# A change to a kernel

A Trainium2 kernel in raw Bass. Each change is traced through the code before it is run; then its result is given, and at the end why.

## The inputs

From the reference program:

~~~python
D_MODEL = 1024
BATCH = 1
SEQ = 2048
DEPTH = 1
D_MIX = D_MODEL
D_POOL = D_MIX // 2
D_SGU = D_MIX - D_POOL
POOL_WINDOWS = (2, 4, 8, 16)
N_POOL_GROUPS = len(POOL_WINDOWS)
POOL_GROUP = D_POOL // N_POOL_GROUPS
N_SGU_HEADS = 4
SGU_HEAD = D_SGU // N_SGU_HEADS
CHUNK = 128
SPLITS = (D_POOL, 2 * D_POOL, 2 * D_POOL + D_SGU, 2 * D_POOL + 2 * D_SGU)
D_IN_PROJ = 2 * D_POOL + 3 * D_SGU
DEEPNORM_ALPHA = (2.0 * DEPTH) ** 0.25
DEEPNORM_BETA = (8.0 * DEPTH) ** -0.25
LN_EPS = 1e-5
kernel_name = "hybrid_pool_sgu_deepnorm_adaln"
_drawn_inputs = setup_inputs
def setup_inputs(seed: int = 0) -> dict:
    key = jax.random.key(seed)
    ks = jax.random.split(key, 16)
    f32 = jnp.float32
    x = jax.random.normal(ks[0], (BATCH, SEQ, D_MODEL), f32)
    c = jax.random.normal(ks[1], (BATCH, D_MODEL), f32)
    w_ada = jax.random.normal(ks[2], (DEPTH, D_MODEL, 3 * D_MODEL), f32) * (0.5 * D_MODEL ** -0.5)
    b_ada = jax.random.normal(ks[3], (DEPTH, 3 * D_MODEL), f32) * 0.02
    w_in = jax.random.normal(ks[4], (DEPTH, D_MODEL, D_IN_PROJ), f32) * D_MODEL ** -0.5
    w_pool = jax.random.normal(ks[5], (DEPTH, N_POOL_GROUPS, POOL_GROUP, POOL_GROUP), f32) * POOL_GROUP ** -0.5
    pool_scale = 1.0 + 0.1 * jax.random.normal(ks[6], (DEPTH, D_POOL), f32)
    sgu_ln_g = 1.0 + 0.1 * jax.random.normal(ks[7], (DEPTH, N_SGU_HEADS, SGU_HEAD), f32)
    sgu_ln_b = 0.02 * jax.random.normal(ks[8], (DEPTH, N_SGU_HEADS, SGU_HEAD), f32)
    w_sgu = jax.random.normal(ks[9], (DEPTH, N_SGU_HEADS, CHUNK, CHUNK), f32) * CHUNK ** -0.5
    b_sgu = 1.0 + 0.1 * jax.random.normal(ks[10], (DEPTH, N_SGU_HEADS, CHUNK), f32)
    w_out = jax.random.normal(ks[11], (DEPTH, D_MIX, D_MODEL), f32) * (D_MIX ** -0.5 * DEEPNORM_BETA)
    ln_g = 1.0 + 0.1 * jax.random.normal(ks[12], (DEPTH, D_MODEL), f32)
    ln_b = 0.02 * jax.random.normal(ks[13], (DEPTH, D_MODEL), f32)
    return {"x": x, "c": c, "w_ada": w_ada, "b_ada": b_ada, "w_in": w_in,
            "w_pool": w_pool, "pool_scale": pool_scale, "sgu_ln_g": sgu_ln_g,
            "sgu_ln_b": sgu_ln_b, "w_sgu": w_sgu, "b_sgu": b_sgu, "w_out": w_out,
            "ln_g": ln_g, "ln_b": ln_b}
def setup_inputs(seed=0):
    import zlib
    import numpy as np
    out = dict(_drawn_inputs(seed))
    spreads = {}
    factors = {'b_ada': 8.0,
     'pool_scale': 8.0,
     'sgu_ln_g': 8.0,
     'sgu_ln_b': 64.0,
     'b_sgu': 8.0,
     'ln_b': 2.772}
    for name, (base, spread) in spreads.items():
        noise = np.random.default_rng([zlib.crc32(name.encode()), seed]).standard_normal(out[name].shape)
        drawn = base * np.exp(spread * noise) if base else spread * noise
        out[name] = __import__('jax').numpy.asarray(drawn.astype(out[name].dtype))
    for name, factor in factors.items():
        out[name] = (out[name] * factor).astype(out[name].dtype)
    return out
~~~

## The kernel

This version passes the check below. Parts that the changes do not touch are left out, as marked.

~~~python
from contextlib import ExitStack
import concourse.bass as bass
from concourse import mybir
ALU = mybir.AluOpType
ACT = mybir.ActivationFunctionType
F32 = mybir.dt.float32
F32R = mybir.dt.float32r
P = 128
T = 512
TILES = T // P
G = 4
WINDOWS = (2, 4, 8, 16)
HALO = 16
EPS = 1e-5
V_UNITS = 4
IN_UNITS = V_UNITS + 4 * G
OUT_UNITS = 8
UNITS = IN_UNITS + OUT_UNITS
FAST = (1, 2)
PRODUCTS = 7
FAST_UNITS = IN_UNITS + 2 * PRODUCTS
PARTS = ((0, 0, 0, 0), (0, 1, 1, 0), (1, 2, 2, 0), (1, 3, 3, 0), (2, 4, 0, 0), (2, 5, 1, 0), (3, 6, 2, 1), (3, 7, 3, 1),
# ... lines 23 to 28 stand in the diff
MOD_COLS = 16
SGU_AFTER = (8, 10, 14, 17)
# ... lines 31 to 35 left out
EARLY = (0, 4, 5, 6, 1, 2, 3, 7)
EARLY_CHANNEL = (4, 5, 6)
EARLY_LANDING = {0: 2, 4: 0, 5: 1, 6: 3, 1: 2, 2: 0, 3: 1, 7: 3}
FIRST_LOOP = 8
XA_UNITS = tuple(V_UNITS + 4 * g for g in range(G))
FOLD_AFTER = {6: 1, 8: 2, 10: 3}
XA_ALONE = (12, 16)
# ... lines 43 to 47 left out
QUARTER = 256
# ... lines 49 to 63 left out
class Steps:
    def __init__(self, sem, per_chunk):
        self.sem, self.per_chunk, self.n = sem, per_chunk, per_chunk
    def begin(self, chunk):
        assert self.n == self.per_chunk
        self.chunk, self.n = chunk, 0
    def then(self, eng, instruction):
        self.n += 1
        instruction.then_inc(self.sem, 1)
        eng.wait_ge(self.sem, self.chunk * self.per_chunk + self.n)
def hybrid_layer(nc, x, x_channels, w_units, mod_units, vectors, b_gate, ln_g, ln_b, b_sgu, w_pool, w_sgu, out):
    D = x.shape[1]
    KT = D // P
    HALF = D // 2
# ... lines 78 to 84 left out
    out_units = nc.dram_tensor("out_units", [PRODUCTS, 2, P, D], F32).ap()
    xa_units = nc.dram_tensor("xa_units", [G, P, D], F32).ap()
    with ExitStack() as ctx:
        def sb(name, shape, dt=F32):
            return ctx.enter_context(nc.sbuf_tensor(name, shape, dt))
        def sem(name):
            return ctx.enter_context(nc.semaphore(name))
        hH, hL = sb("h_high", [P, KT, T], F32R), sb("h_low", [P, KT, T], F32R)
        yH, yL = sb("y_high", [P, KT, T], F32R), sb("y_low", [P, KT, T], F32R)
        wF = sb("w_float", [P, F_SLOTS, 1024])
        wH, wL = sb("w_high", [P, S_SLOTS, 1024], F32R), sb("w_low", [P, S_SLOTS, 1024], F32R)
        xn = sb("x_norm", [P, TILES, D])
        z = sb("z", [P, TILES, D])
        lngB, lnbB, gateB = sb("ln_g_rows", [P, D]), sb("ln_b_rows", [P, D]), sb("gate_rows", [P, D])
        gv = sb("v_gelu", [P, TILES, T])
        wS, mS = sb("w_spare", [P, 1024]), sb("mod_spare", [P, 2, 1024])
        meanB, rstdB = sb("x_mean_rows", [P, T])[:, :], sb("x_rstd_rows", [P, T])[:, :]
        wt = sb("w_sgu_turned", [P, G * P])
        wpF = sb("w_pool", [P, G * P])
# ... lines 104 to 112 left out
        mixed = sb("mixed", [P, T])
# ... lines 114 to 130 left out
        aH, aL = sb("ys_high", [P, G, T // 2], F32R), sb("ys_low", [P, G, T // 2], F32R)
        macc = gv
        lastH, lastL = [t[:, :, :].rearrange("p k t -> p (k t)").rearrange("p (s n) -> p s n", n=1024)
                        for t in (hH, hL)]
        lst = sb("last_stats", [P, 4, 6])
# ... lines 136 to 147 stand in the diff
        z_stored = [sem(f"z_stored{j}") for j in range(TILES)]
        vec_landed, small_landed, rows_landed = sem("vec_landed"), sem("small_landed"), sem("rows_landed")
        wsgu_landed, bgate_landed = sem("wsgu_landed"), sem("b_gate_landed")
        const_ready, ident_zero, mask_ready = sem("const_ready"), sem("ident_zero"), sem("mask_ready")
        x_rstd, v_rstd, z_rstd = sem("x_rstd_ready"), sem("v_rstd_ready"), sem("z_rstd_ready")
        w_high, w_low = sem("w_high_ready"), sem("w_low_ready")
        unit_done = sem("unit_done")
        low_stored = [sem(f"w_low_stored{i}") for i in range(S_SLOTS)]
        v_low_stored = sem("v_w_low_stored")
        low_landed = [sem(f"w_low_landed{i}") for i in range(S_SLOTS)]
        vec_turned, vec_ready = sem("vec_turned"), sem("vec_ready")
        c_tanh, c_ready = sem("c_tanh_ready"), sem("c_ready")
        mod_multiplied, mod_used = sem("mod_unit_used_by_tensor"), sem("mod_unit_used_by_vector")
# ... lines 161 to 166 left out
        xa_landed = [sem(f"xa_landed{i}") for i in range(len(XA_ALONE))]
        xa_stored, pool_landed = sem("xa_stored"), sem("w_pool_landed")
        gate_summed, gate_ready = sem("gate_summed"), sem("gate_ready")
# ... lines 170 to 181 left out
        sgu_done = sem("sgu_product_done")
        yp_ready, yp_high, yp_low = sem("yp_ready"), sem("yp_high_ready"), sem("yp_low_ready")
        ys_summed, ys_mixed, ys_ready = sem("sgu_summed"), sem("sgu_mixed"), sem("ys_ready")
# ... lines 185 to 191 stand in the diff
        part_read = sem("product_added_to_z")
# ... lines 193 to 195 left out
        pool_steps = Steps(sem("pool_steps"), sum(range(2, 2 + G)))
        v_steps, x_steps = Steps(sem("v_steps"), 2 * TILES), Steps(sem("x_steps"), 2 * TILES)
        z_steps = [Steps(sem("z_first_half_steps"), TILES), Steps(sem("z_second_half_steps"), 4 * TILES)]
        def wait(eng, s, value):
            if not isinstance(value, int) or value > 0:
                eng.wait_ge(s, value)
# ... lines 202 to 204 left out
        def units(c):
            return FAST_UNITS if c in FAST else UNITS
        def base(c):
            return sum(units(i) for i in range(c))
        def own(c, n):
            return (c, n) if n < units(c) else (c + 1, n - units(c))
        def low_loaded(c, n):
            return c > 0 and n < IN_UNITS
        def lows(c, n):
            return n + 1 if c == 0 else UNITS + sum(units(i) - IN_UNITS for i in range(1, c)) + n - IN_UNITS + 1
        def low_loads(c, n):
            before = sum(1 for i in range(1, c) for u in range(IN_UNITS) if (base(i) + u) % S_SLOTS == (base(c) + n) % S_SLOTS)
            return before + n // S_SLOTS + 1
        def classic(c):
            return sum(1 for i in range(c) if i not in FAST)
# ... lines 220 to 225 left out
        def early_w(unit):
            if unit < V_UNITS:
                return tuple(t[:, 2 * unit:2 * unit + 2, :].rearrange("p a b -> p (a b)") for t in (yH, yL))
# ... lines 229 to 243 stand in the diff
            return (B[:, 0, :], B[:, 1, :]) if g == 0 else (A[:, 0, :], A[:, 1, :])
        def mod_column(k):
            return k + 1 if k < SINGLE else 3 + k // 2
        def w_of(c, n):
            if c == 0 and n in EARLY:
                return early_w(n)
            return wH[:, (base(c) + n) % S_SLOTS, :], wL[:, (base(c) + n) % S_SLOTS, :]
# ... lines 251 to 259 stand in the diff
            return X_STATS_IN, X_ROWS_IN, X_CENTRE_IN, H_IN
# ... lines 261 to 265 left out
        def m_wait(eng, m):
            nth = sum(1 for i in range(m + 1) if m_sem(i) == m_sem(m))
            eng.wait_ge(m_landed[m_sem(m)], nth * 16)
        block = ctx.enter_context(nc.Block())
        @block.sync
# ... lines 271 to 284 stand in the diff
                    if c == FAST[0] and n == IN_UNITS:
                        sp.wait_ge(out_stored, G * PRODUCTS * 16)
                    source = out_units[(n - IN_UNITS) // 2, (n - IN_UNITS) % 2]
                elif n in XA_UNITS and not first:
# ... lines 289 to 295 stand in the diff
            def store_low(n):
                sp.wait_ge(w_low, max(n + 1, len(EARLY)))
                stored = v_low_stored if n < V_UNITS else low_stored[n % S_SLOTS]
                sp.dma_start(low_units[n], w_of(0, n)[1].bitcast(F32)).then_inc(stored, 16)
# ... lines 300 to 315 stand in the diff
            def load_m(m):
                before = m - M_SLOTS
                if before in PE_MODS:
                    sp.wait_ge(mod_multiplied, PE_MODS.index(before) + 1)
                elif before >= 0:
                    sp.wait_ge(mod_used, DVE_MODS.index(before) + 1)
                sp.dma_start(m_slot(m), mod_units[m]).then_inc(m_landed[m_sem(m)], 16)
            sp.dma_start(vec_rows[:, :], vectors).then_inc(vec_landed, 16)
            def load_early(unit):
                i = EARLY_LANDING[unit]
                held = [u for u in EARLY[:EARLY.index(unit)] if EARLY_LANDING[u] == i]
                if held:
                    sp.wait_ge(w_low, EARLY.index(held[-1]) + 1)
                sp.dma_start(early_float(unit), w_units[unit]).then_inc(early_landed[i], 16)
# ... lines 330 to 354 left out
            sp.dma_start(bsguB[:, :], b_sgu.broadcast_to([P, G * P])).then_inc(small_landed, 16)
# ... lines 356 to 361 left out
            sp.wait_ge(w_low, len(EARLY))
            sp.dma_start(bgate_row, b_gate).then_inc(bgate_landed, 16)
            def chunk(c, first, last):
                _, x_rows_in, _, _ = x_tables(c)
                for n in range(V_UNITS if first else 0, units(c)):
                    if first and n == V_UNITS + 2:
                        sp.wait_ge(gate_added, GATE_UNITS)
                        for i, unit in enumerate(XA_ALONE):
                            sp.dma_start(w_float(c, unit), w_units[unit]).then_inc(xa_landed[i], 16)
# ... lines 371 to 378 stand in the diff
                    if first and n in (12, 13):
# ... lines 380 to 391 stand in the diff
                    if first and n == 14:
                        sp.wait_ge(gate_added, 6)
                        sp.dma_start(lngB[:, :], ln_g.broadcast_to([P, D])).then_inc(rows_landed, 16)
                        sp.dma_start(lnbB[:, :], ln_b.broadcast_to([P, D])).then_inc(rows_landed, 16)
                    if not first and 2 <= n < 2 + TILES:
                        j = n - 2
                        sp.wait_ge(z_ready, (c - 1) * TILES + j + 1)
                        sp.dma_start(out_tiles[c - 1, j], z[:, j, :]).then_inc(z_stored[j], 16)
# ... lines 400 to 403 left out
                    if not last and n == x_rows_in:
# ... lines 405 to 407 left out
                            .then_inc(rows_stored, 16)
# ... lines 409 to 415 stand in the diff
                        sp.wait_ge(rows_stored, (c + 1) * 32)
                        for r, rows in enumerate((meanB, rstdB)):
                            sp.dma_start(rows, token_rows[r:r + 1, :].broadcast_to([P, T]))\
                                .then_inc(token_rows_landed, 16)
                    if 17 <= n < 17 + TILES:
                        j = n - 17
                        if first:
                            sp.wait_ge(gate_added, GATE_UNITS + 1)
# ... lines 424 to 429 stand in the diff
                sp.wait_ge(z_ready, (CHUNKS - 1) * TILES + j + 1)
                sp.dma_start(out_tiles[CHUNKS - 1, j], z[:, j, :]).then_inc(z_stored[j], 16)
            for half in range(2):
                cut = slice(half * HALF, (half + 1) * HALF)
                sp.wait_ge(tail_halves, half + 1)
                sp.dma_start(out_tiles[CHUNKS - 1, TILES - 1][:, cut], z[:, TILES - 1, cut])\
                    .then_inc(z_stored[TILES - 1], 16)
            for j in range(TILES):
                sp.wait_ge(z_stored[j], (CHUNKS + (j == TILES - 1)) * 16)
        @block.gpsimd
        def _(pool):
# ... lines 441 to 449 left out
            def x_rstds(c, j):
                pool.wait_ge(x_stats, c * TILES + j + 1)
                rstd(x_rstd, xve[:, j:j + 1], xrs[:, j:j + 1], minus_half[:, 0:1])
            pool.wait_ge(const_ready, 4)
            for j in range(TILES):
                x_rstds(0, j)
                if j < TILES - 1:
                    pool.wait_ge(x_rstd, j + 1)
                    nc.gpsimd.tensor_scalar(xoff[:, j:j + 1], xmv[:, j, 0:1], xrs[:, j:j + 1], -1.0,
                                            ALU.mult, ALU.mult).then_inc(x_offset, 1)
# ... lines 460 to 463 left out
            nc.gpsimd.affine_select(out=ws, in_=ws, compare_op=ALU.is_ge, fill=0.0, base=0,
                                    pattern=[[0, G], [-1, P]], channel_multiplier=1).then_inc(mask_ready, 1)
# ... lines 466 to 504 stand in the diff
                        z_rstds(c - 1, j)
# ... lines 506 to 524 stand in the diff
        @block.scalar
        def _(act):
            def early_high(unit):
                i = EARLY_LANDING[unit]
                nth = sum(1 for u in EARLY[:EARLY.index(unit) + 1] if EARLY_LANDING[u] == i)
                act.wait_ge(early_landed[i], nth * 16)
                nc.scalar.activation(early_w(unit)[0], early_float(unit), ACT.Copy).then_inc(w_high, 1)
            def split_high(c, n):
                c, n = own(c, n)
                wait(act, unit_done, base(c) + n - S_SLOTS + 1)
# ... lines 535 to 541 stand in the diff
                        act.wait_ge(v_low_stored, V_UNITS * 16)
                    nc.scalar.dma_start(w_of(c, n)[1].bitcast(F32), low_units[n])\
                        .then_inc(low_landed[(base(c) + n) % S_SLOTS], 16)
                nc.scalar.activation(w_of(c, n)[0], w_float(c, n), ACT.Copy).then_inc(w_high, 1)
            def h_evacuate(c, k):
                shift, scale = modc[:, k // 2, k % 2:k % 2 + 1], modc[:, k // 2, 2 + k % 2:3 + k % 2]
                if c == 0:
                    act.wait_ge(x_turned, k + 1)
                    act.wait_ge(mod_ready, mod_column(k))
                    wait(act, h_low, k - 1)
# ... lines 552 to 554 left out
                else:
                    act.wait_ge(xT_ready, (c - 1) * KT + k + 1)
                    act.wait_ge(unit_done, base(c - 1) + IN_UNITS)
# ... lines 558 to 569 left out
            def fold_copy(g):
                act.wait_ge(folded, g + 1)
                for half, bank in enumerate(fold_banks(g)):
                    done = nc.scalar.activation(xa_float(g)[:, half * T:(half + 1) * T], bank, ACT.Copy)
# ... lines 574 to 596 left out
            act.wait_ge(unit_done, V_UNITS)
            for j in range(TILES):
                nc.scalar.activation(gv[:, j, :], A[:, j, :], ACT.Gelu).then_inc(v_gelu, 1)
            act.wait_ge(unit_done, V_UNITS + 1)
# ... lines 601 to 603 left out
            act.wait_ge(unit_done, V_UNITS + 2)
            nc.scalar.activation(tanh[:, :], B[:, 1, :], ACT.Tanh, scale=0.5).then_inc(ga_tanh, 1)
            act.wait_ge(unit_done, V_UNITS + 3)
            nc.scalar.activation(ug[:, :], B[:, 2, :], ACT.Gelu).then_inc(u_gelu, 1)
            split_high(0, FIRST_LOOP + 1)
            act.wait_ge(yp_ready, 1)
            nc.scalar.activation(yH[:, 0, :], yP[:, :], ACT.Copy).then_inc(yp_high, 1)
            def chunk(c, first, last):
                sgu_after, mix_in, ys_in = places(first)
                _, _, _, h_in = x_tables(c)
                for n in range(FIRST_LOOP if first else 0, IN_UNITS + 1 if last else units(c)):
                    if not (last and n in LAST_SPLITS_IN):
                        split_high(c, n + AHEAD)
# ... lines 617 to 623 stand in the diff
                        fold_copy(FOLD_AFTER[n - 1])
                    g, step = (n - V_UNITS - 1) // 4, (n - V_UNITS - 1) % 4
                    if n > V_UNITS and g < G:
                        act.wait_ge(unit_done, base(c) + n)
                        if step == 0:
                            wait(act, pooled, c * G + g)
                            nc.scalar.activation(X[:, HALO:], B[:, 0, :], ACT.Copy).then_inc(xa_copied, 1)
                        if step == 1:
                            wait(act, gb_gated, c * G + g)
# ... lines 633 to 635 left out
                        if step == 2:
                            wait(act, ys_mixed, c * G + g)
# ... lines 638 to 641 left out
                    for g in range(G):
                        if n == V_UNITS + 4 * g + 3:
                            act.wait_ge(yp_ready, c * G + g + 1)
# ... lines 645 to 676 left out
        def _(dve):
# ... lines 678 to 714 left out
            def mod_sum(m):
# ... lines 716 to 722 left out
                for a in range(1024 // wide):
                    rows, c_col = m_slot(m)[:, a * wide:(a + 1) * wide], csilu[:, first_col + a:first_col + a + 1]
# ... lines 725 to 789 left out
            def gate_sum(k):
                m_wait(dve, MOD_COLS + k)
                rows = m_slot(MOD_COLS + k)
# ... lines 793 to 820 left out
            def pooling(c, g, first):
# ... lines 822 to 838 left out
                mean = vec.scalar_tensor_tensor(out=dst[:, HALO:], in0=src[:, HALO:], scalar=1.0 / w,
                                                in1=X[:, HALO:], op0=ALU.mult, op1=ALU.subtract)
                if first:
                    head = slice(HALO, HALO + w - 1)
                    setup.then(dve, mean)
                    setup.then(dve, vec.tensor_tensor(dst[:, head], src[:, head], count_inv[:, 0:w - 1], ALU.mult))
                    mean = vec.tensor_tensor(dst[:, head], dst[:, head], X[:, head], ALU.subtract)
                mean.then_inc(pooled, 1)
            def gate(tanh_ready, gated, out_t, bank, value):
                dve.wait_ge(tanh_ready, value)
                vec.scalar_tensor_tensor(out=out_t[:, :], in0=tanh[:, :], scalar=1.0, in1=B[:, bank, :],
                                         op0=ALU.add, op1=ALU.mult).then_inc(gated, 1)
            def y_pool(c, g):
# ... lines 852 to 868 stand in the diff
                summed = mixed[:, :].rearrange("p (j t) -> p j t", j=TILES)
                bank = A[:, 2 + g % 2, :].rearrange("p (j t) -> p j t", j=TILES)
                addend = E[:, g:g + 1, :].broadcast_to([P, TILES, P])
                vec.scalar_tensor_tensor(out=summed, in0=bank, scalar=scale, in1=addend,
                                         op0=ALU.mult, op1=ALU.add).then_inc(ys_summed, 1)
            def mix(c, g):
                dve.wait_ge(ys_summed, c * G + g + 1)
                dve.wait_ge(u_gelu, c * G + g + 1)
                vec.tensor_tensor(mixed[:, :], mixed[:, :], ug[:, :], ALU.mult).then_inc(ys_mixed, 1)
            def y_low(c, g, high, low, row, src):
                dve.wait_ge(high, c * G + g + 1)
                if c == 0 and g == 0:
                    dve.wait_ge(v_low_stored, V_UNITS * 16)
                if c in FAST and src is mixed:
                    vec.tensor_tensor(aL[:, g, :], mixed[:, 0:T // 2], aH[:, g, :].bitcast(F32), ALU.subtract)
                    src = s12
                vec.tensor_tensor(yL[:, row, :], src[:, :], yH[:, row, :].bitcast(F32), ALU.subtract).then_inc(low, 1)
# ... lines 886 to 891 stand in the diff
                for p, (product, bank, j, half) in enumerate(PARTS):
                    if product != i:
                        continue
                    cut = slice(half * HALF, (half + 1) * HALF)
                    psum = (A, B)[bank // 4][:, bank % 4, :]
                    earlier = [o for o in range(p) if PARTS[o][2:] == (j, half)]
                    if earlier:
                        dve.wait_ge(part_read, nth + earlier[0] + 1)
                        ins = vec.tensor_tensor(z[:, j, cut], psum, z[:, j, cut], ALU.add)
                    else:
                        dve.wait_ge(z_landed[j], (c + 1) * 16)
                        ins = vec.scalar_tensor_tensor(out=z[:, j, cut], in0=z[:, j, cut], scalar=ALPHA, in1=psum,
                                                       op0=ALU.mult, op1=ALU.add)
                    ins.then_inc(part_read, 1)
            def z_stats_of(c, j):
                last_part = max(p for p in range(len(PARTS)) if PARTS[p][2] == j)
                dve.wait_ge(part_read, FAST.index(c) * len(PARTS) + last_part + 1)
# ... lines 909 to 911 left out
                vec.tensor_scalar(zve[:, j:j + 1], zmv[:, j, 1:2], EPS, None, ALU.add).then_inc(z_stats, 1)
# ... lines 913 to 924 left out
            def z_half(c, j, half, bank, nth):
# ... lines 926 to 928 left out
                product = vec.tensor_tensor(tanh[:, :], bank[:, j, :], gateB[:, cut], ALU.mult)
# ... lines 930 to 960 left out
            def chunk(c, first, last):
# ... lines 962 to 971 left out
                sgu_after, mix_in, ys_in = places(first)
# ... lines 973 to 975 left out
                for n in range(FIRST_LOOP if first else 0, IN_UNITS + 1 if last else units(c)):
# ... lines 977 to 997 left out
                    if n > V_UNITS and g < G:
# ... lines 999 to 1003 left out
                        if step == 3:
                            wait(dve, ys_ready, c * G + g)
                            gate(gb_tanh, gb_gated, sgb, 3, c * G + g + 1)
                    for g in range(G):
# ... lines 1008 to 1011 left out
                        if n == ys_in[g]:
                            dve.wait_ge(ys_mixed, c * G + g + 1)
                            dve.wait_ge(gb_gated, c * G + g + 1)
# ... lines 1015 to 1020 stand in the diff
                        gate_bias()
                    if last and n in LAST_SPLITS_IN:
                        for unit in LAST_SPLITS_IN[n]:
                            if unit < IN_UNITS + 4:
                                split_low(c, unit)
                            else:
                                i = unit - IN_UNITS - 4
                                dve.wait_ge(last_high, i + 1)
                                vec.tensor_tensor(lastL[:, i, :], xn[:, i, :], lastH[:, i, :].bitcast(F32),
                                                  ALU.subtract).then_inc(last_low, 1)
                    if n == V_UNITS + 1:
# ... lines 1032 to 1041 left out
                    if not last and n in h_in:
                        for k in h_in[n]:
# ... lines 1044 to 1049 stand in the diff
                            if first:
                                dve.wait_ge(gate_ready, 2)
                                dve.wait_ge(rows_landed, 32)
                            dve.wait_ge(unit_done, base(c) + IN_UNITS + 4)
                        z_half(c, j, 0, A, j)
            run_chunks(chunk)
            z_steps[1].begin(classic(CHUNKS - 1))
            tail_steps.begin(0)
            for nth, (j, half) in enumerate(LAST_DONE[:-3]):
                dve.wait_ge(last_done, nth + 1)
                z_half(CHUNKS - 1, j, half, (A, B)[half], nth)
# ... lines 1061 to 1064 left out
            for nth in range(len(LAST_DONE) - 3, len(LAST_DONE)):
                piece = nth - (len(LAST_DONE) - 3)
                lo, hi = ((0, HALF), (HALF, HALF + QUARTER), (HALF + QUARTER, D))[piece]
                dve.wait_ge(last_done, nth + 1)
# ... lines 1069 to 1085 left out
        def _(pe):
# ... lines 1087 to 1092 left out
            def token_unit(w, q, tiles, banks, actH, actL, j_order=range(TILES), parts=(0, 1), passes=(0, 1, 2)):
                for j in j_order:
                    cut = slice(j * P, (j + 1) * P)
                    for a in parts:
                        k, row = tiles[a], slice(a * T, (a + 1) * T)
# ... lines 1098 to 1287 left out
            def last_block(j, half, i, bank, lo=0, hi=T):
# ... lines 1289 to 1291 left out
                for a, k in enumerate((i, G + i)):
                    row = slice(a * T + lo, a * T + hi)
                    done = product(bank, yH[:, k, cut], yL[:, k, cut], high[:, row], low[:, row],
                                   start=(i == 0 and a == 0), stop=(i == 3 and a == 1))
                return done
            def last_products(c):
                pe.wait_ge(yp_ready, (c + 1) * G)
                pe.wait_ge(ys_summed, (c + 1) * G)
                for j, half, parts in LAST_ORDER:
# ... lines 1301 to 1303 left out
                    for i in parts:
# ... lines 1305 to 1310 left out
                        done = last_block(j, half, i, (A, B)[half][:, j, :])
# ... lines 1312 to 1314 left out
                for lo, bank in ((0, B[:, TILES - 1, 0:QUARTER]), (QUARTER, A[:, 0, 0:QUARTER])):
                    for i in range(4):
                        done = last_block(TILES - 1, 1, i, bank, lo, lo + QUARTER)
                    done.then_inc(last_done, 1)
            def fast_unit(c, w, i, r):
                nth = FAST.index(c)
# ... lines 1321 to 1330 left out
                for qq in range(2):
# ... lines 1332 to 1342 left out
                    for t in range(2):
                        psum = (A, B)[bank0 // 4][:, bank0 % 4 + t, :]
                        cut = slice(col + t * P, col + (t + 1) * P)
                        done = product(psum, high[:, at, cut], low[:, at, cut], w[0][:, block], w[1][:, block],
# ... lines 1347 to 1408 left out
def kernel(x, c, w_ada, b_ada, w_in, w_pool, pool_scale, sgu_ln_g, sgu_ln_b, w_sgu, b_sgu, w_out, ln_g, ln_b):
# ... lines 1410 to 1414 left out
    kt, half = d // P, d // 2
# ... lines 1416 to 1420 left out
    units = [by_rows(wi[2 * q:2 * q + 2, :, col_v:col_v + T]) for q in range(V_UNITS)]
# ... lines 1422 to 1428 left out
    for k in range(SINGLE):
        one = wa[:, :, 0:2, k * P:(k + 1) * P].reshape(kt, P, 2 * P)
# ... lines 1431 to 1459 left out
~~~

## The check

Each version is built for the chip and then run in the instruction-level simulator with its race detector on. The run must end, and the outputs must be finite and agree with the reference within bounds. A version can fail by a data race, a semaphore race, a deadlock, NaN or inf, wrong values, a read of memory that it has not written, or a refusal by the build. The simulator fills memory that was never written with NaN and refuses most reads of bytes that still belong to an earlier tile.

## Change 1, to the kernel above

~~~diff
--- before.py
+++ after.py
@@ -23,6 +23,10 @@
          (4, 4, 0, 1), (4, 5, 1, 1), (5, 6, 0, 1), (5, 7, 1, 1), (6, 4, 2, 1), (6, 4, 2, 0), (6, 5, 3, 1), (6, 5, 3, 0))
 READ_IN = {IN_UNITS + 3 + 2 * i: i for i in range(PRODUCTS - 1)}
 LATE_IN = {25: 0, 26: 1, 27: 2, 28: 3}
+PREP_LOAD_IN = {(0, 18): 0, (0, 19): 1, (0, 27): 2, (1, 6): 3}
+GATE_IN = {(0, 23): 0, (0, 26): 1, (1, 2): 2, (1, 8): 3}
+SUMS_IN = {(0, 24): 0, (0, 27): 1, (1, 4): 2, (1, 9): 3}
+PREP_STORE_IN = {(0, 25): 0, (1, 1): 1, (1, 6): 2, (1, 11): 3}
 F_SLOTS = 2
 S_SLOTS = 4
 AHEAD = 2
@@ -136,12 +140,11 @@
         xT = xn.rearrange("p j d -> p (j d)").rearrange("p (k t) -> p k t", t=T)
         bsguB, wsN = mixed, yP
         s12, s34 = wS[:, 0:T], mS[:, :, :].rearrange("p a (b n) -> p (a b) n", b=2)
-        t12, t4 = wS, wpF
         bgate_row = wS[0:1, :]
         A = ctx.enter_context(nc.psum_tensor("bank_a", [P, 4, T], F32))
         B = ctx.enter_context(nc.psum_tensor("bank_b", [P, 4, T], F32))
-        w_landed = [sem(f"w_landed{i}") for i in range(F_SLOTS)]
-        early_landed = w_landed + [sem("w_landed_gate_rows"), sem("w_landed_spare")]
+        w_landed = [sem(f"w_landed{i}") for i in range(2 * F_SLOTS)]
+        early_landed = w_landed[:F_SLOTS] + [sem("w_landed_gate_rows"), sem("w_landed_spare")]
         m_landed = [sem(f"m_landed{i}") for i in range(M_SLOTS)]
         xn_landed = [sem(f"xn_landed{j}") for j in range(TILES)]
         z_landed = [sem(f"z_landed{j}") for j in range(TILES)]
@@ -185,7 +188,7 @@
         ys_high, ys_low = sem("ys_high_ready"), sem("ys_low_ready")
         z_added, z_stats, z_ready = sem("z_added"), sem("z_stats_ready"), sem("z_ready")
         last_landed = [sem(f"last_w_landed{i}") for i in range(4)]
-        prep_landed = [[sem(f"prep{b}_landed{h}") for h in range(2)] for b in range(2)]
+        prep_landed = [sem(f"prep_landed{h}") for h in range(2)]
         prep_steps, prep_ready, out_stored = Steps(sem("prep_steps"), 3), sem("prep_ready"), sem("out_units_stored")
         s_steps, s12_ready, s34_ready = sem("s1_ready"), sem("s12_ready"), sem("s34_ready")
         s34_high, s34_low = sem("s34_high_ready"), sem("s34_low_ready")
@@ -229,15 +232,26 @@
             return wH[:, unit % S_SLOTS, :], wL[:, unit % S_SLOTS, :]
         def early_float(unit):
             return (wF[:, 0, :], wF[:, 1, :], gateB[:, :], wS[:, :])[EARLY_LANDING[unit]]
+        def landing(c, n):
+            if c == 0 and n in XA_ALONE:
+                return None
+            if c in FAST and n >= IN_UNITS and (n - IN_UNITS) % 4 >= 2:
+                return F_SLOTS + n % F_SLOTS
+            return n % F_SLOTS
+        def loaded(slot, c, n):
+            return [(i, u) for i in range(c + 1) for u in range(len(EARLY) if i == 0 else 0, units(i))
+                    if (i, u) <= (c, n) and landing(i, u) == slot]
         def landed_at(c, n):
-            early = sum(1 for u in EARLY if EARLY_LANDING[u] == n % F_SLOTS) - len(EARLY) // F_SLOTS
-            first = c == 0
-            early -= sum(1 for u in XA_ALONE if u % F_SLOTS == n % F_SLOTS and not (first and n < u))
-            return ((base(c) + n) // F_SLOTS + 1 + early) * 16
+            slot = landing(c, n)
+            early = sum(1 for u in EARLY if EARLY_LANDING[u] == slot) if slot < F_SLOTS else 0
+            return (len(loaded(slot, c, n)) + early) * 16
         def w_float(c, n):
             if c == 0 and n in XA_ALONE:
                 return mS[:, XA_ALONE.index(n), :]
-            return wF[:, n % F_SLOTS, :]
+            slot = landing(c, n)
+            if slot < F_SLOTS:
+                return wF[:, slot, :]
+            return gv[:, 2 * (slot - F_SLOTS):2 * (slot - F_SLOTS) + 2, :].rearrange("p j t -> p (j t)")
         def xa_float(g):
             return w_float(0, XA_UNITS[g])
         def fold_banks(g):
@@ -251,9 +265,13 @@
         def y_float(c, g):
             return wpF[:, :] if c in FAST and g % 2 else yP[:, :]
         def prep_tile(q, half):
-            if q % 2 == 0:
+            if q in (0, 2):
                 return mS[:, half, :]
-            return gv[:, 2 * half:2 * half + 2, :].rearrange("p j t -> p (j t)")
+            if q == 1:
+                return gv[:, 2 * half:2 * half + 2, :].rearrange("p j t -> p (j t)")
+            return z[:, half, :]
+        def prep_sums(q):
+            return (wS[:, :], wpF[:, :]) if q < G - 1 else (z[:, 2, :], z[:, 3, 0:T])
         def x_tables(c):
             if c in FAST:
                 return FAST_X_STATS_IN, FAST_X_ROWS_IN, FAST_X_CENTRE_IN, FAST_H_IN
@@ -271,14 +289,19 @@
         def _(sp):
             def load_w(c, n):
                 c, n = own(c, n)
-                held_c, held = (c, n - F_SLOTS) if n >= F_SLOTS or c == 0 else (c - 1, units(c - 1) + n - F_SLOTS)
-                if low_loaded(held_c, held):
-                    sp.wait_ge(w_high, base(held_c) + held + 1)
-                else:
-                    wait(sp, w_low, lows(held_c, held))
                 first = c == 0
                 if first and n in XA_ALONE:
                     return
+                slot = landing(c, n)
+                held = loaded(slot, c, n)[:-1]
+                if slot >= F_SLOTS:
+                    sp.wait_ge(sgu_done, (c + 1) * G)
+                if held and low_loaded(*held[-1]):
+                    sp.wait_ge(w_high, base(held[-1][0]) + held[-1][1] + 1)
+                elif held:
+                    sp.wait_ge(w_low, lows(*held[-1]))
+                else:
+                    sp.wait_ge(w_low, len(EARLY))
                 if first and n == XA_UNITS[1] + F_SLOTS:
                     sp.wait_ge(xa_stored, 32)
                 if c in FAST and n >= IN_UNITS:
@@ -289,7 +312,7 @@
                     source = xa_units[XA_UNITS.index(n)]
                 else:
                     source = w_units[n]
-                sp.dma_start(wF[:, n % F_SLOTS, :], source).then_inc(w_landed[n % F_SLOTS], 16)
+                sp.dma_start(w_float(c, n), source).then_inc(w_landed[slot], 16)
             def store_xa(g):
                 sp.wait_ge(fold_copied, g + 1)
                 sp.dma_start(xa_units[g], xa_float(g)).then_inc(xa_stored, 16)
@@ -300,16 +323,19 @@
             def prep_load(q):
                 if q == 0:
                     sp.wait_ge(w_low, XA_ALONE[-1] + 1)
-                elif q == 1:
+                if q == 1:
                     sp.wait_ge(sgu_done, G)
-                else:
-                    sp.wait_ge(out_stored, (q - 1) * PRODUCTS * 16)
+                if q == 2:
+                    sp.wait_ge(out_stored, PRODUCTS * 16)
+                if q == G - 1:
+                    for j in range(TILES):
+                        sp.wait_ge(z_stored[j], 16)
                 for half in range(2):
-                    sp.dma_start(prep_tile(q, half), w_units[IN_UNITS + half * G + q]).then_inc(prep_landed[q % 2][half], 16)
+                    sp.dma_start(prep_tile(q, half), w_units[IN_UNITS + half * G + q]).then_inc(prep_landed[half], 16)
             def prep_store(q):
                 sp.wait_ge(prep_ready, q + 1)
-                zero, one = prep_tile(q, 0), prep_tile(q, 1)
-                for i, half_unit in enumerate((zero[:, 0:T], t4[:, :], zero[:, T:], t12[:, 0:T], t12[:, T:], one[:, 0:T],
+                zero, one, (t12, t4) = prep_tile(q, 0), prep_tile(q, 1), prep_sums(q)
+                for i, half_unit in enumerate((zero[:, 0:T], t4, zero[:, T:], t12[:, 0:T], t12[:, T:], one[:, 0:T],
                                                one[:, T:])):
                     cut = slice(q % 2 * T, (q % 2 + 1) * T)
                     sp.dma_start(out_units[i, q // 2][:, cut], half_unit).then_inc(out_stored, 16)
@@ -371,8 +397,8 @@
                         store_xa(1)
                     if n + 2 * AHEAD < IN_UNITS + 4 or not last:
                         load_w(c, n + 2 * AHEAD)
-                    if first and V_UNITS < n < FIRST_LOOP:
-                        for unit in ((4, 5, 6, 7), (0, 1), (2, 3))[n - V_UNITS - 1]:
+                    if first and n in (5, 9, 10):
+                        for unit in {5: (4, 5, 6, 7), 9: (0, 1), 10: (2, 3)}[n]:
                             store_low(unit)
                     if first and FIRST_LOOP <= n + AHEAD < IN_UNITS:
                         store_low(n + AHEAD)
@@ -380,12 +406,10 @@
                         store_xa(n - 10)
                     if first and n == UNITS - 1:
                         sp.wait_ge(xa_stored, G * 16)
-                    if first and n in (18, 19, 24, 26):
-                        prep_load((18, 19, 24, 26).index(n))
-                    if first and n in (23, 25, 27):
-                        prep_store((23, 25, 27).index(n))
-                    if c == 1 and n == 1:
-                        prep_store(G - 1)
+                    if (c, n) in PREP_STORE_IN:
+                        prep_store(PREP_STORE_IN[c, n])
+                    if (c, n) in PREP_LOAD_IN:
+                        prep_load(PREP_LOAD_IN[c, n])
                     if last and 6 <= n < 6 + 4:
                         sp.wait_ge(h_high, CHUNKS * KT)
                         sp.dma_start(xn[:, n - 6, :], w_units[IN_UNITS + 4 + n - 6]).then_inc(last_landed[n - 6], 16)
@@ -409,7 +433,8 @@
                         sp.dma_start(token_rows[1].rearrange("(j p) -> p j", p=P), xrs[:, :],
                                      allow_slow_non_contiguous=True)\
                             .then_inc(rows_stored, 16)
-                        for i in range(TILES):
+                    if not last and x_rows_in <= n < x_rows_in + TILES:
+                        for i in (n - x_rows_in,) if c in FAST else (range(TILES) if n == x_rows_in else ()):
                             sp.dma_start(xT[:, 2 * i:2 * i + 2, :], x_channels[c + 1][:, 2 * i:2 * i + 2, :])\
                                 .then_inc(xT_landed[i], 16)
                     if not last and n == x_rows_in + 1:
@@ -424,6 +449,8 @@
                             sp.wait_ge(gate_summed, 2)
                         else:
                             sp.wait_ge(z_stored[j], c * 16)
+                            if c == FAST[0]:
+                                sp.wait_ge(out_stored, G * PRODUCTS * 16)
                         sp.dma_start(z[:, j, :], x_tiles[c, j]).then_inc(z_landed[j], 16)
             run_chunks(chunk)
             for j in range(TILES - 1):
@@ -466,39 +493,6 @@
             def z_rstds(c, j):
                 pool.wait_ge(z_stats, c * TILES + j + 1)
                 rstd(z_rstd, zve[:, j:j + 1], zrs[:, j:j + 1], minus_half[:, 0:1])
-            def prepare_out_units():
-                gp = nc.gpsimd
-                pool.wait_ge(gate_ready, 2)
-                for q in range(G):
-                    prep_steps.begin(q)
-                    zero, one = prep_tile(q, 0), prep_tile(q, 1)
-                    for half, t in enumerate((zero, one)):
-                        rows = t.rearrange("p (b n) -> p b n", b=2)
-                        gate = gateB[:, half * HALF:(half + 1) * HALF].rearrange("p (o n) -> p o n", o=1)
-                        pool.wait_ge(prep_landed[q % 2][half], (q // 2 + 1) * 16)
-                        done = gp.tensor_tensor(rows, rows, gate.broadcast_to([P, 2, T]), ALU.mult)
-                    prep_steps.then(pool, done)
-                    b21, b11, b22, b12 = zero[:, 0:T], zero[:, T:], one[:, 0:T], one[:, T:]
-                    wait(pool, out_stored, q * PRODUCTS * 16)
-                    prep_steps.then(pool, gp.tensor_tensor(t12[:, 0:T], b12, b11, ALU.subtract))
-                    prep_steps.then(pool, gp.tensor_tensor(t12[:, T:], b22, t12[:, 0:T], ALU.subtract))
-                    gp.tensor_tensor(t4[:, :], b21, t12[:, T:], ALU.subtract)
-                    gp.tensor_tensor(b12, b22, b12, ALU.subtract).then_inc(prep_ready, 1)
-            def sums_of_y(c, g):
-                gp, nth, half = nc.gpsimd, FAST.index(c) * G + g, T // 2
-                if nth == 0:
-                    pool.wait_ge(out_stored, G * PRODUCTS * 16)
-                pool.wait_ge(ys_ready, c * G + g + 1)
-                pool.wait_ge(yp_ready, c * G + g + 1)
-                pool.wait_ge(ys_low, c * G + g)
-                a12, a22 = y_float(c, g)[:, 0:half], y_float(c, g)[:, half:]
-                a11, a21 = mixed[:, 0:half], mixed[:, half:]
-                gp.tensor_tensor(s12[:, 0:half], a21, a22, ALU.add).then_inc(s_steps, 1)
-                pool.wait_ge(s_steps, nth + 1)
-                gp.tensor_tensor(s12[:, half:], s12[:, 0:half], a11, ALU.subtract).then_inc(s12_ready, 1)
-                gp.tensor_tensor(s34[:, g, 0:half], a11, a21, ALU.subtract)
-                pool.wait_ge(s12_ready, nth + 1)
-                gp.tensor_tensor(s34[:, g, half:], a12, s12[:, half:], ALU.subtract).then_inc(s34_ready, 1)
             def chunk(c, first, last):
                 if not first:
                     for j in range(TILES):
@@ -506,19 +500,9 @@
                 for j in range(TILES):
                     pool.wait_ge(v_stats, c * TILES + j + 1)
                     rstd(v_rstd, vve[:, j, :], vrs[:, j, :], minus_half[:, :])
-                if c in FAST:
-                    x_rstds(c + 1, 0)
-                    x_rstds(c + 1, 1)
-                    sums_of_y(c, 0)
-                    x_rstds(c + 1, 2)
-                    x_rstds(c + 1, 3)
-                    for g in range(1, G):
-                        sums_of_y(c, g)
-                elif not last:
+                if not last:
                     for j in range(TILES):
                         x_rstds(c + 1, j)
-                if first:
-                    prepare_out_units()
             run_chunks(chunk)
             for j in range(TILES):
                 z_rstds(CHUNKS - 1, j)
@@ -535,7 +519,7 @@
                 if c == 0 and n in XA_ALONE:
                     act.wait_ge(fold_copied, XA_UNITS.index(n) + 1)
                 else:
-                    act.wait_ge(w_landed[n % F_SLOTS], landed_at(c, n))
+                    act.wait_ge(w_landed[landing(c, n)], landed_at(c, n))
                 if low_loaded(c, n):
                     if c == 1 and n < S_SLOTS:
                         act.wait_ge(low_stored[n], (IN_UNITS // S_SLOTS - 1) * 16)
@@ -617,7 +601,7 @@
                     if n == V_UNITS:
                         act.wait_ge(unit_done, base(c) + V_UNITS)
                         if c == FAST[0]:
-                            act.wait_ge(out_stored, G * PRODUCTS * 16)
+                            act.wait_ge(out_stored, 2 * PRODUCTS * 16)
                         for j in range(TILES):
                             nc.scalar.activation(gv[:, j, :], A[:, j, :], ACT.Gelu).then_inc(v_gelu, 1)
                     if first and n - 1 in FOLD_AFTER:
@@ -852,17 +836,13 @@
                 dve.wait_ge(pooled, c * G + g + 1)
                 wait(dve, yp_low, c * G + g)
                 dve.wait_ge(ga_gated, c * G + g + 1)
-                if c in FAST and g >= 2:
-                    dve.wait_ge(s34_ready, FAST.index(c) * G + g - 1)
                 if c == FAST[0] and g == 1:
-                    dve.wait_ge(out_stored, G * PRODUCTS * 16)
+                    dve.wait_ge(out_stored, (G - 1) * PRODUCTS * 16)
                 vec.scalar_tensor_tensor(out=y_float(c, g), in0=S[(g + 1) % 2][:, HALO:], scalar=halfc[:, g:g + 1],
                                          in1=sga[:, :], op0=ALU.mult, op1=ALU.mult).then_inc(yp_ready, 1)
             def sgu_sum(c, g, first):
                 dve.wait_ge(sgu_done, c * G + g + 1)
                 wait(dve, ys_low, c * G + g)
-                done = sum(1 for i in FAST if i < c) * G + (g if c in FAST else 0)
-                wait(dve, s34_ready, done)
                 if first and g == 0:
                     dve.wait_ge(e_ready, 1)
                 scale = halfc[:, G + g:G + g + 1]
@@ -886,6 +866,37 @@
             def late_low(c, g):
                 dve.wait_ge(s34_high, FAST.index(c) * G + g + 1)
                 vec.tensor_tensor(yL[:, g, :], s34[:, g, :], yH[:, g, :].bitcast(F32), ALU.subtract).then_inc(s34_low, 1)
+            def gate_weights(q):
+                dve.wait_ge(gate_ready, 2)
+                prep_steps.begin(q)
+                for half in range(2):
+                    rows = prep_tile(q, half).rearrange("p (b n) -> p b n", b=2)
+                    gate = gateB[:, half * HALF:(half + 1) * HALF].rearrange("p (o n) -> p o n", o=1)
+                    dve.wait_ge(prep_landed[half], (q + 1) * 16)
+                    done = vec.tensor_tensor(rows, rows, gate.broadcast_to([P, 2, T]), ALU.mult)
+                prep_steps.then(dve, done)
+            def sum_weights(q):
+                zero, one, (t12, t4) = prep_tile(q, 0), prep_tile(q, 1), prep_sums(q)
+                b21, b11, b22, b12 = zero[:, 0:T], zero[:, T:], one[:, 0:T], one[:, T:]
+                if 0 < q < G - 1:
+                    dve.wait_ge(out_stored, q * PRODUCTS * 16)
+                prep_steps.then(dve, vec.tensor_tensor(t12[:, 0:T], b12, b11, ALU.subtract))
+                prep_steps.then(dve, vec.tensor_tensor(t12[:, T:], b22, t12[:, 0:T], ALU.subtract))
+                vec.tensor_tensor(t4, b21, t12[:, T:], ALU.subtract)
+                vec.tensor_tensor(b12, b22, b12, ALU.subtract).then_inc(prep_ready, 1)
+            def sums_of_y(c, g):
+                nth, half = FAST.index(c) * G + g, T // 2
+                if nth == 0:
+                    dve.wait_ge(out_stored, (G - 1) * PRODUCTS * 16)
+                dve.wait_ge(ys_ready, c * G + g + 1)
+                a12, a22 = y_float(c, g)[:, 0:half], y_float(c, g)[:, half:]
+                a11, a21 = mixed[:, 0:half], mixed[:, half:]
+                vec.tensor_tensor(s12[:, 0:half], a21, a22, ALU.add).then_inc(s_steps, 1)
+                vec.tensor_tensor(s34[:, g, 0:half], a11, a21, ALU.subtract)
+                dve.wait_ge(s_steps, nth + 1)
+                vec.tensor_tensor(s12[:, half:], s12[:, 0:half], a11, ALU.subtract).then_inc(s12_ready, 1)
+                dve.wait_ge(s12_ready, nth + 1)
+                vec.tensor_tensor(s34[:, g, half:], a12, s12[:, half:], ALU.subtract).then_inc(s34_ready, 1)
             def add_parts(c, i):
                 nth = FAST.index(c) * len(PARTS)
                 dve.wait_ge(unit_done, base(c) + IN_UNITS + 2 * i + 2)
@@ -1015,6 +1026,8 @@
                             vec.tensor_tensor(mixed[:, :], mixed[:, :], sgb[:, :], ALU.mult).then_inc(ys_ready, 1)
                         if n == V_UNITS + 4 * g + 3:
                             y_low(c, g, yp_high, yp_low, g, y_float(c, g))
+                        if n == ys_in[g] and c in FAST:
+                            sums_of_y(c, g)
                         if n == ys_in[g]:
                             y_low(c, g, ys_high, ys_low, G + g, mixed)
                     if first and n == GATE_BIAS_IN:
@@ -1044,6 +1057,10 @@
                             h_split(c + 1, k)
                     if c in FAST and n in LATE_IN:
                         late_low(c, LATE_IN[n])
+                    if (c, n) in GATE_IN:
+                        gate_weights(GATE_IN[c, n])
+                    if (c, n) in SUMS_IN:
+                        sum_weights(SUMS_IN[c, n])
                     if c not in FAST and n >= IN_UNITS + 4:
                         j = n - IN_UNITS - 4
                         if j == 0:
~~~

### Trace

1. The hunks in order.
 - Four tables place the out-weight preparation at (chunk, n) points.
 - `t12`/`t4` give way to `prep_sums`. `w_landed` grows to four semaphores, and `prep_landed` shrinks to two.
 - `landing`, `loaded`, `landed_at` and `w_float` put some fast units into `gv`.
 - `prep_tile(3)` moves to `z[:, 0]` and `z[:, 1]`; its sums go to `z[:, 2]` and `z[:, 3]`.
 - `load_w` and `prep_load` get new waits. `store_low` of units 0 to 3 moves from n = 6, 7 to n = 9, 10.
 - The `xT` loads of fast chunks spread over four trips. `z` loads in chunk 1 wait for `out_stored`.
 - Pool loses `prepare_out_units` and `sums_of_y`; VectorE gains `gate_weights`, `sum_weights` and `sums_of_y`.
 - The gelu of chunk 1 waits for 2 * 7 * 16, and `y_pool` g = 1 for 3 * 7 * 16. `s34_ready` waits go from `y_pool` and `sgu_sum`.

2. Constants: `IN_UNITS` = 20, `UNITS` = 28, `FAST_UNITS` = 34, chunks 0 to 3. In chunks 1 and 2, units 22, 23, 26, 27, 30 and 31 land in slots 2, 3, 2, 3, 2, 3. The others use n % 2. `gv[:, 2*(slot-2):...+2, :]` holds 2 * 512 = 1024 elements, the width of a unit. Shapes agree.

3. Are the landed counts right? Slot 0 in chunk 0 has early units 4 and 2, then 8, 10, 14, since 12 is excluded. `landed_at(0, 14)` = (3 + 2) * 16 = 80, the fifth DMA on that semaphore. Slot 1 has early 5 and 3, then 9, 11, 13, so unit 13 also reads 80. Slot 2 starts with (1, 22) at 16 and (1, 26) at 32; (2, 22) is the fourth, at 64. `early_landed` takes only `w_landed[:F_SLOTS]` plus its own two. The counts match.

4. Can a slot be overwritten early? `held` is the last earlier load of the same slot. (1, 26) waits for the low split of (1, 22) through `w_low`. Units whose lows are loaded need only `w_high`, because VectorE does not read their float. (1, 20) in slot 0 holds (1, 18), which is low-loaded, so `w_high` is enough. The first `gv` load of a chunk waits for `sgu_done` at (c + 1) * 4, after the last spatial product. The next gelu waits `unit_done` at base + 4, which lies behind every product of the preceding chunk and hence its splits. No overwrite is found.

5. Preparation 0: load at (0, 18), gating at (0, 23), sums at (0, 24), store at (0, 25). SP waits `prep_ready` 1 at n = 25, and VectorE needs nothing issued later. Preparation 1: load at (0, 19), gate at 26, sums at 27 after `out_stored` 112, store at (1, 1). Preparation 2: load at (0, 27) after 112, gate at (1, 2), sums at (1, 4) after 224, store at (1, 6). Each wait finds its DMA issued earlier in SP order. The (1, 6) trip calls `prep_store(2)` before `prep_load(3)`, whose waits are for `z_stored` of stores that SP issues at n = 2 to 5, so that load adds no cycle.

6. Buffers of preparation 3: SP waits all four `z_stored` at 16 before loading `z[:, 0]` and `z[:, 1]`. VectorE then waits `prep_landed` 64 before it touches `z`, so its writes to `z[:, 2]` and `z[:, 3]` follow the stores of chunk 0 through SP. Loads of x into z at n = 17 to 20 wait `out_stored` 448, after the store at (1, 11). The first fast out-unit load also waits 448.

7. Who else holds the prep buffers? `gv` of preparation 1 is released at 224, which the gelu waits for. `mS`, `wS` and `wpF` of preparation 2 are released at 336, which `sums_of_y` and `y_pool(1, 1)` wait for. Preparation 3 uses only `z`, so 336 is the right level.

8. Can other increments meet those waits? Store 1 must finish before `sum_weights(2)`, so 224 is exact. For 336, store 3 needs `prep_ready` 4 from VectorE at (1, 9). If `sums_of_y(1, 0)` sits at n = 8 or 9, its wait precedes that increment and 336 is exact. `gb_gated` for g = 0 comes at n = 8, so `ys_in[0]` is at least 8. Its table is left out; a value of 10 would put the wait behind that increment. This stays a risk.

9. `sums_of_y` on VectorE: `mixed` is behind `ys_ready`. `y_float` is behind `yp_high`, waited by `y_low` at n = 4 + 4g + 3, earlier in the queue for each group. The second half of `s12` waits `s_steps`, and the last subtraction waits `s12_ready`. The Trainium skill (VectorE page) says the DRAIN alone does not make a same-engine read-after-write safe; every such pair here has a wait. Reuse of `s12` follows `ys_high`, waited by the preceding `y_low`. The removed `s34_ready` waits guarded Pool's reads, which are now VectorE's own; the waits for `yp_low` in `y_pool` and for `ys_low` in `sgu_sum` still stand ahead of the overwrites.

10. `gate_weights`: both products precede `prep_steps.then`, on the second; FIFO completion covers the first. `begin` requires n = 3, and gate plus two sums give 3. The final `t4` and `b12` writes follow the wait on `t12`, and `prep_ready` sits on the last. `z` and `gateB` are SBUF operands starting at partition 0, all legal for VectorE.

11. Delayed `store_low`: at SP n = 9, `load_w(0, 13)` comes first and waits `w_low` 12, unit 11's split, made at VectorE trip n = 9. Only afterwards are units 0 and 1 stored, and 2 and 3 at n = 10. `y_low(0, 0)` waits `v_low_stored` 64. If VectorE calls it before its loop at n = 8, the two block each other. The pool-side call for g = 0 would fall at n = 7, outside the first loop, and its place is left out. ScalarE's matching high copy is before its loop, which makes this a real suspicion. The next VectorE wait on `yp_low` 1 is `y_pool(0, 1)`, in group 1, so a call at or after n = 9 would also serve. Unseen lines decide it.

12. Staggered `xT`: trip `x_rows_in + i` issues the same four pieces, each on its own semaphore; non-fast chunks issue all at the first trip. Pool now runs four x rstds after the v rstds, with no wait on sums left.

13. Weighing: no printed line closes a cycle or leaves a hazard open. The riskiest spots are the delayed `v_low_stored` and the place of the 336 wait. The riskiest new access, preparation in `z`, is closed by the `z_stored[j]` waits and the `out_stored` 448 wait. The forecast is a narrow pass, with a deadlock through `v_low_stored` as the main alternative.

Verdict before the run: it passes the check (chance of passing: 57 in 100).

### Result

The version deadlocked.

~~~text
DeadlockException: Deadlock detected!
simulate(): machine quiescent with 19 timeline(s) still parked — deadlock:
  core 0 I-148: parked on SemWait { wait: SyncWait { sync_type: semaphore, id: 138, ant_name: Some("w_low_ready"), wait_mode: sem_ge_imm, wait_value: Some(11), wait_reg: None }, receive_overhead_ns: 0 }
  core 0 I-1954: parked on SemWait { wait: SyncWait { sync_type: semaphore, id: 144, ant_name: Some("v_w_low_stored"), wait_mode: sem_ge_imm, wait_value: Some(64), wait_reg: None }, receive_overhead_ns: 7 }
  core 0 I-4101: parked on SemWait { wait: SyncWait { sync_type: semaphore, id: 138, ant_name: Some("w_low_ready"), wait_mode: sem_ge_imm, wait_value: Some(11), wait_reg: None }, receive_overhead_ns: 12 }
  core 0 I-643: parked on SemWait { wait: SyncWait { sync_type: semaphore, id: 181, ant_name: Some("x_stats_ready"), wait_mode: sem_ge_imm, wait_value: Some(5), wait_reg: None }, receive_overhead_ns: 35 }
[cut]
~~~

## Trying a fix

Step 11 suspected this cycle but tied it to unit 13's wait for 12. One wait for `w_low_ready` 11 fits SP's `store_low(10)` at n = 8, before the moved stores of units 0 to 3 at n = 9 and 10. The wait for `v_w_low_stored` 64 is that of VectorE's `y_low(0, 0)`, which likely precedes its split of unit 10. Stores at n = 6 and 7, as before, supply 64 ahead of SP's wait. The message is cut. Two orderings are added as well. `prep_load(0)` and `prep_load(1)` can be in flight together on one `prep_landed[half]`; parity semaphores separate them. Store 3 is put behind the 336 increments of stores 0 to 2 by an SP wait of its own.

~~~diff
--- before.py
+++ after.py
@@ -189,5 +189,5 @@
         z_added, z_stats, z_ready = sem("z_added"), sem("z_stats_ready"), sem("z_ready")
         last_landed = [sem(f"last_w_landed{i}") for i in range(4)]
-        prep_landed = [sem(f"prep_landed{h}") for h in range(2)]
+        prep_landed = [[sem(f"prep{b}_landed{h}") for h in range(2)] for b in range(2)]
         prep_steps, prep_ready, out_stored = Steps(sem("prep_steps"), 3), sem("prep_ready"), sem("out_units_stored")
         s_steps, s12_ready, s34_ready = sem("s1_ready"), sem("s12_ready"), sem("s34_ready")
@@ -332,7 +332,9 @@
                         sp.wait_ge(z_stored[j], 16)
                 for half in range(2):
-                    sp.dma_start(prep_tile(q, half), w_units[IN_UNITS + half * G + q]).then_inc(prep_landed[half], 16)
+                    sp.dma_start(prep_tile(q, half), w_units[IN_UNITS + half * G + q]).then_inc(prep_landed[q % 2][half], 16)
             def prep_store(q):
                 sp.wait_ge(prep_ready, q + 1)
+                if q == G - 1:
+                    sp.wait_ge(out_stored, q * PRODUCTS * 16)
                 zero, one, (t12, t4) = prep_tile(q, 0), prep_tile(q, 1), prep_sums(q)
                 for i, half_unit in enumerate((zero[:, 0:T], t4, zero[:, T:], t12[:, 0:T], t12[:, T:], one[:, 0:T],
@@ -398,6 +400,6 @@
                     if n + 2 * AHEAD < IN_UNITS + 4 or not last:
                         load_w(c, n + 2 * AHEAD)
-                    if first and n in (5, 9, 10):
-                        for unit in {5: (4, 5, 6, 7), 9: (0, 1), 10: (2, 3)}[n]:
+                    if first and n in (5, 6, 7):
+                        for unit in {5: (4, 5, 6, 7), 6: (0, 1), 7: (2, 3)}[n]:
                             store_low(unit)
                     if first and FIRST_LOOP <= n + AHEAD < IN_UNITS:
@@ -873,5 +875,5 @@
                     rows = prep_tile(q, half).rearrange("p (b n) -> p b n", b=2)
                     gate = gateB[:, half * HALF:(half + 1) * HALF].rearrange("p (o n) -> p o n", o=1)
-                    dve.wait_ge(prep_landed[half], (q + 1) * 16)
+                    dve.wait_ge(prep_landed[q % 2][half], (q // 2 + 1) * 16)
                     done = vec.tensor_tensor(rows, rows, gate.broadcast_to([P, 2, T]), ALU.mult)
                 prep_steps.then(dve, done)
~~~

The first stores return to their earlier SP trips, before `store_low(10)`, so `v_w_low_stored` can reach 64. Parity counts become 16, 16, 32 and 32 for preparations 0 to 3. The wait for 336 at (1, 11) follows stores 0 to 2, issued by (1, 6), and adds no cycle. Two more semaphores are a small risk. A second fault in the relocated VectorE work, around left-out call places, weighs more. A pass is somewhat likelier than not. Chance of passing: 72 in 100.

The patched version passed the check.

The pass confirms that the cycle is gone; it was not run on a chip. The patch cures the deadlock and gives up the later store of units 0 to 3. No run tested the two added orderings alone or showed the check needing them. A first `sums_of_y` by n = 9 would order store 3 behind the 336 increments already, making SP's wait spare.

## Why change 1 failed

A wait on an in-order queue must not stand ahead of an instruction that the wait itself depends on. `max(n + 1, len(EARLY))` in `store_low` makes every later store depend on VectorE's split of the same unit, and `y_low` makes VectorE depend on units 0 to 3. Before the change, the stores of units 0 to 3 at n = 6 and 7 stood ahead of the wait for `w_low` 11 in `store_low(10)`, at n = 8. The places of the `y_low(0, 0)` call and of unit 10's split on VectorE are left out; the parked waits for 64 and for 11 show that the call comes first.

A chip would hang too (not run): the Trainium skill's page on debugging hangs lists an unsatisfiable set of semaphore waits as a cause.

The trace in hindsight. Step 11 reached the right pair, but began at "SP n = 9" with `w_low` 12. It never ran n = 8, where the helper call after the early stores stops SP first.

It then allowed a `y_low(0, 0)` call at or after n = 9. The printed call fires at `n == V_UNITS + 4 * g + 3`, which is 7 for g = 0, while VectorE's loop starts at `FIRST_LOOP` = 8. ScalarE's matching `yH[:, 0, :]` copy stands before its own loop. Both point to a call ahead of the loop, so the suspicion deserved the forecast.

Steps 5 and 8 did not weigh the two preparation loads that share one `prep_landed[half]`. The patched version separates them. It also orders store 3 behind 336 by an SP wait.

To carry over. When a DMA store is moved later on an in-order issuing queue, list every wait now ahead of it, helper calls in the skipped trips included, and check that none needs an instruction queued behind a wait for that store's own semaphore.
